# A change to a kernel

A Trainium2 kernel in Tile. Each change is traced through the code before it is run; then its result is given, and at the end why.

## The inputs

From the reference program:

~~~python
D_MODEL = 1024
BATCH = 1
SEQ = 256
DEPTH = 2
GRID_W = 64
CTX_LEN = 256
BLOCK = 128
WINDOW = 128
ROPE_THETA = 10000.0
EPS = 1e-6
NEG = -1e30
A_HEADS = 8
A_KV = 2
A_HD = 128
B_HEADS = 8
B_KV = 2
B_HD = 128
C_HEADS = 4
C_DK = 256
C_DV = 512
D_FF = 4 * D_MODEL
N_MOD = 6
A_Q = A_HEADS * A_HD
A_KVW = A_KV * A_HD
B_Q = B_HEADS * B_HD
B_KVW = B_KV * B_HD
C_QK = C_HEADS * C_DK
C_V = C_HEADS * C_DV
IN_SIZES = (A_Q, A_KVW, A_KVW, B_Q, B_KVW, B_KVW, C_QK, C_QK, C_V, C_V, D_MODEL, D_MODEL, D_MODEL)
IN_WIDTH = sum(IN_SIZES)
kernel_name = "hybrid_parallel_gqa_window_retention_dit"
_drawn_inputs = setup_inputs
def setup_inputs(seed: int = 0) -> dict:
    key = jax.random.key(seed)
    ks = jax.random.split(key, 24)
    f32 = jnp.float32
    nrm = lambda k, shape, fan: jax.random.normal(k, shape, f32) * (fan ** -0.5)
    gain = lambda k, shape: 1.0 + 0.05 * jax.random.normal(k, shape, f32)
    gamma0 = 1.0 - 2.0 ** (-5.0 - jnp.arange(C_HEADS, dtype=f32))
    base_logit = jnp.log(gamma0) - jnp.log1p(-gamma0)
    return {
        "x": jax.random.normal(ks[0], (BATCH, SEQ, D_MODEL), f32),
        "c": jax.random.normal(ks[1], (BATCH, D_MODEL), f32),
        "ctx": jax.random.normal(ks[2], (BATCH, CTX_LEN, D_MODEL), f32),
        "c_ctx": jax.random.normal(ks[3], (D_MODEL,), f32),
        "w_ada": 0.5 * nrm(ks[4], (DEPTH, D_MODEL, N_MOD * D_MODEL), D_MODEL),
        "b_ada": 0.02 * jax.random.normal(ks[5], (DEPTH, N_MOD * D_MODEL), f32),
        "norm1_g": gain(ks[6], (DEPTH, D_MODEL)),
        "norm2_g": gain(ks[7], (DEPTH, D_MODEL)),
        "w_in": nrm(ks[8], (DEPTH, D_MODEL, IN_WIDTH), D_MODEL),
        "qn_g": gain(ks[9], (DEPTH, A_HD)),
        "kn_g": gain(ks[10], (DEPTH, A_HD)),
        "sink": jax.random.normal(ks[11], (DEPTH, B_HEADS), f32),
        "ret_logit": base_logit + 0.1 * jax.random.normal(ks[12], (DEPTH, 2, C_HEADS), f32),
        "ret_norm_g": gain(ks[13], (DEPTH, C_V)),
        "w_pa": nrm(ks[14], (DEPTH, A_Q, D_MODEL), A_Q),
        "w_pb": nrm(ks[15], (DEPTH, B_Q, D_MODEL), B_Q),
        "w_pc": nrm(ks[16], (DEPTH, C_V, D_MODEL), C_V),
        "w_o": nrm(ks[17], (DEPTH, D_MODEL, D_MODEL), D_MODEL),
        "w_ff1": nrm(ks[18], (DEPTH, D_MODEL, D_FF), D_MODEL),
        "w_ff2": nrm(ks[19], (DEPTH, D_FF, D_MODEL), D_FF),
        "final_g": gain(ks[20], (D_MODEL,)),
    }
def setup_inputs(seed=0):
    import zlib
    import numpy as np
    out = dict(_drawn_inputs(seed))
    spreads = {}
    factors = {'norm1_g': 3.631,
     'qn_g': 8.0,
     'kn_g': 8.0,
     'sink': 64.0,
     'ret_norm_g': 7.444,
     'norm2_g': 3.882}
    for name, (base, spread) in spreads.items():
        noise = np.random.default_rng([zlib.crc32(name.encode()), seed]).standard_normal(out[name].shape)
        drawn = base * np.exp(spread * noise) if base else spread * noise
        out[name] = __import__('jax').numpy.asarray(drawn.astype(out[name].dtype))
    for name, factor in factors.items():
        out[name] = (out[name] * factor).astype(out[name].dtype)
    return out
~~~

## The kernel

This version passes the check below. Parts that the changes do not touch are left out, as marked.

~~~python
import numpy as np
import concourse.bass as bass
import concourse.tile as tile
from concourse import mybir
F32 = mybir.dt.float32
F32R = mybir.dt.float32r
I32 = mybir.dt.int32
AF = mybir.ActivationFunctionType
ALU = mybir.AluOpType
AX = mybir.AxisListType
P = 128
D = 1024
KT = D // P
LAT = 256
CTX = 256
TOK = LAT + CTX
DEPTH = 2
GRID_W = 64
EPS = 1e-6
NEG = -1e30
HD = 128
C_HEADS = 4
FF = 4 * D
A_Q, A_K, A_V = 0, 1024, 1280
B_Q, B_K, B_V = 1536, 2560, 2816
C_Q, C_K, C_V, C_G = 3072, 4096, 5120, 7168
G_A, G_B, G_C = 9216, 10240, 11264
N_UNITS = DEPTH * 200 + 16 + 32 + 48 + 6
RAW_BUFS = 6
AHEAD = 3
S_AHEAD = 3
NE = 4
G_STAT = 1
G_SPREAD = 3
G_MID = 2
G_AHEAD = 2
A0 = 5
EARLY = 2
STAT = 0
SPREAD = 1
WARM2 = 3
SPOT = 1
LATE = 5
S_BADA = 0
S_N1 = S_BADA + DEPTH * 48
S_N2 = S_N1 + DEPTH * 8
S_FG = S_N2 + DEPTH * 8
S_QN = S_FG + 8
S_KN = S_QN + DEPTH
S_C = S_KN + DEPTH
S_RN = S_C + 16
S_SINK = S_RN + DEPTH * 16
S_LOGIT = S_SINK + DEPTH * 8
S_N = S_LOGIT + DEPTH * 8
T_ID = 0
T_SEL = 128
T_COSA = T_SEL + 2
T_SINA, T_COSC, T_SINC = T_COSA + 256, T_COSA + 512, T_COSA + 768
T_D = T_COSA + 1024
T_N = T_D + 384
class Pair:
    def __init__(self, h, l):
        self.h, self.l = h, l
    def cols(self, a, b):
        return Pair(self.h[:, a:b], self.l[:, a:b])
class Unit:
    def __init__(self, kind, mat, layer, ks, col):
        self.desc = (kind, mat, layer, tuple(ks), col)
        self.raw = self.pair = None
        self.eng = None
        self.n = 768 if kind == "K" else 1024
class Item:
    def __init__(self, units, run, split=True, need=None):
        self.units, self.run, self.split, self.need = units, run, split, need
class Builder:
    def __init__(self, tc, stream, xT, cvec, small, tabs, out, pools):
        self.tc, self.nc = tc, tc.nc
        self.T, self.S, self.V = tc.nc.tensor, tc.nc.scalar, tc.nc.vector
        self.stream, self.xT, self.cvec, self.small_d, self.tabs_d, self.out = stream, xT, cvec, small, tabs, out
        self.pool, self.stp, self.ps, self.const = pools
        self.units = []
        self.items = []
        self.side = []
        self.now = 0
        self.forced = 0
        self.limit = 2
    def s2(self, dt=F32, shape=(128, 512), name="s2"):
        return self.pool.tile(list(shape), dt, tag="s2", name=name)
    def p4(self, shape=(128, 2, 512), name="p4"):
        return self.pool.tile(list(shape), F32R, tag="p4", name=name)
    def st(self, n, name="st"):
        return self.stp.tile([128, 8], F32, tag="st", name=name)[:, 0:n]
    def bank(self, tag, name=None):
        return self.ps.tile([128, 512], F32, tag=tag, name=name or tag)
    def pair(self, n, wide=False):
        if n == TOK or wide:
            t = self.p4(name="pair")
        else:
            t = self.s2(F32R, (128, 2, 256), name="pairs")
        return Pair(t[:, 0, 0:n], t[:, 1, 0:n])
    def split(self, pair, src, eng=None):
        self.S.activation(out=pair.h, in_=src, func=AF.Copy)
        (eng or self.V).tensor_tensor(out=pair.l, in0=src, in1=pair.h.bitcast(F32), op=ALU.subtract)
    def mm3(self, out, w, x, first, last):
        mm = self.T.matmul
        mm(out, lhsT=w.h, rhs=x.h, start=first, stop=False)
        mm(out, lhsT=w.h, rhs=x.l, start=False, stop=False)
        mm(out, lhsT=w.l, rhs=x.h, start=False, stop=last)
    def rsqrt(self, src, n, mult):
        V = self.V
# ... lines 111 to 122 left out
    def col_stats(self, sq, n, bank="S"):
        ps = self.bank(bank, "stat")
        for t in range(n // 128):
            self.T.matmul(ps[:, t:t + 1], lhsT=sq[:, t * 128:(t + 1) * 128], rhs=self.ones[:, 0:1], start=True, stop=True)
        return ps[:, 0:n // 128]
    def spread(self, r, n, bank="S"):
        dg = self.s2(name="diag")
        R = self.bank(bank, "R")
        for t in range(n // 128):
            c = slice(t * 128, (t + 1) * 128)
            self.V.tensor_scalar(out=dg[:, c], in0=self.ident, scalar1=r[:, t:t + 1], scalar2=None, op0=ALU.mult)
            self.T.matmul(R[:, c], lhsT=self.ones, rhs=dg[:, c], start=True, stop=True)
        return R
    def load_to(self, n):
        n = min(n, len(self.units))
        while self.loaded < n:
            u = self.units[self.loaded]
            u.raw = self.pool.tile([128, 1024], F32, tag="raw", name="raw")
            self.nc.sync.dma_start(out=u.raw[:, 0:u.n], in_=self.stream[self.loaded][:, 0:u.n])
            self.loaded += 1
    def split_to(self, n):
        n = min(n, len(self.units))
        while self.done < n:
            u = self.units[self.done]
            self.load_to(self.done + 1)
            if u.split:
                H, L = self.p4((128, 1024), "wh"), self.p4((128, 1024), "wl")
                u.pair = Pair(H, L)
                self.split(u.pair.cols(0, u.n), u.raw[:, 0:u.n], u.eng)
            self.done += 1
            self.load_to(self.done + RAW_BUFS)
    def push(self, fn, delay=None, cond=None):
        self.side.append((self.now + (self.delay if delay is None else delay), cond, fn))
    def side_step(self, force=False):
        for i, (t, cond, fn) in enumerate(self.side):
            if (force or t <= self.now) and (cond is None or cond()):
                del self.side[i]
                fn()
                return True
        return False
class Layers(Builder):
    def setup(self):
        nc, V, S, T = self.nc, self.V, self.S, self.T
        c = self.const
        self.small = c.tile([128, S_N], F32, name="small")
        self.tabs = c.tile([128, T_N], F32, name="tabs")
# ... lines 169 to 177 left out
        self.ones = c.tile([128, 128], F32, name="ones")
        V.memset(self.ones, 1.0)
        self.warm(26)
        self.sT = c.tile([128, 8, 32], F32, name="sT")
        V.memset(self.sT, 0.0)
        cc = self.small[:, S_C:S_C + 16]
        th = c.tile([128, 16], F32, name="th")
# ... lines 185 to 187 left out
        self.mods = [c.tile([128, 6, 8, 2], F32, name=f"mods{l}") for l in range(DEPTH)]
        self.G = [c.tile([128, 2, 8, 2], F32, name=f"G{l}") for l in range(DEPTH)]
        self.g1h = [c.tile([128, 8, 2], F32, name=f"g1h{l}") for l in range(DEPTH)]
    def warm(self, n):
        ps = self.bank("S", "warm")
        for _ in range(n):
            self.T.matmul(ps[:, 0:128], lhsT=self.ones, rhs=self.ones, start=True, stop=True)
    def load_tables(self):
        self.nc.sync.dma_start(out=self.tabs[:, T_COSA:T_N], in_=self.tabs_d[:, T_COSA:T_N])
        self.nc.sync.dma_start(out=self.small[:, S_RN:S_N], in_=self.small_d[:, S_RN:S_N])
    def setup_late(self):
        V, S, c = self.V, self.S, self.const
        self.mask = c.tile([128, 384], F32, name="mask")
# ... lines 201 to 204 left out
        self.gnh = c.tile([128, DEPTH * 16], F32, name="gnh")
        V.tensor_scalar(out=self.gnh, in0=self.small[:, S_RN:S_RN + DEPTH * 16], scalar1=0.5, scalar2=None, op0=ALU.mult)
        self.nsink = c.tile([128, DEPTH * 8], F32, name="nsink")
# ... lines 208 to 210 left out
        t = [c.tile([128, n], F32, name=f"ls{i}") for i in range(4)]
        self.lg = c.tile([128, n], F32, name="lg")
        self.nlg = c.tile([128, n], F32, name="nlg")
        self.lg256 = c.tile([128, n], F32, name="lg256")
# ... lines 215 to 228 left out
    def load_x(self):
        self.X = [self.s2(name=f"x{k}") for k in range(KT)]
        for k in range(KT):
            self.nc.sync.dma_start(out=self.X[k], in_=self.xT[k])
    def bada(self, l, md):
        return self.small[:, S_BADA + l * 48 + md * 8:S_BADA + l * 48 + md * 8 + 8]
    def ada_fine(self, l, k, units):
        T, V = self.T, self.V
        ps = self.bank("S", "adaf")
        for j, u in enumerate(units):
            for i in range(4):
                T.matmul(ps[32 * i:32 * i + 32, 0:256], lhsT=self.sT[:, 4 * j + i, :], rhs=u.raw[:, i * 256:(i + 1) * 256],
                         start=(j == 0), stop=(j == 1), tile_position=(0, 32 * i))
        cp = self.s2(name="adac")
        self.S.activation(out=cp[:, 0:256], in_=ps[:, 0:256], func=AF.Copy)
        return ps, cp
    def ada_fine_end(self, l, k, ps, cp):
        T, V = self.T, self.V
        for c in range(2):
            T.matmul(ps[:, 256 + 2 * c:258 + 2 * c], lhsT=cp[:, c * 128:(c + 1) * 128], rhs=self.sel, start=True, stop=True)
        for md in range(2):
            V.tensor_scalar(out=self.mods[l][:, md, k, :], in0=ps[:, 256 + 2 * md:258 + 2 * md], scalar1=self.bada(l, md)[:, k:k + 1],
                            scalar2=None, op0=ALU.add)
        self.ada_gain(l, 0, k)
    def ada_gain(self, l, which, k, n=2):
        o = (S_N1, S_N2)[which] + l * 8 + k
        self.V.tensor_scalar(out=self.G[l][:, which, k, 0:n], in0=self.mods[l][:, 1 + 3 * which, k, 0:n], scalar1=1.0,
                             scalar2=self.small[:, o:o + 1], op0=ALU.add, op1=ALU.mult)
    def ada_factors(self):
        self.sb = {}
        for r in range(2):
            for j in range(2):
                c, t = self.s2(name="cb"), self.s2(name="ct")
                self.nc.scalar.dma_start(out=c, in_=self.cvec[:, r, j * 512:(j + 1) * 512])
                self.S.activation(out=t, in_=c, func=AF.Tanh, scale=0.5)
                self.V.scalar_tensor_tensor(out=c, in0=t, scalar=1.0, in1=c, op0=ALU.add, op1=ALU.mult)
                self.sb[r, j] = c
    def ada_items(self, l, md):
        hold = {}
        rs = range(2) if l == 0 or md < 2 else range(1)
        def step(f, u):
            def run():
                E, V = self.nc.gpsimd, self.V
                if f == 0:
                    hold["acc"] = self.const.tile([128, 2, 2, 8], F32, tag="adaacc", name="adaacc", bufs=2)
                for r in rs:
                    for j in range(2):
                        junk = u.raw[:, j * 512:(j + 1) * 512] if r == rs[-1] else self.s2(name="junk")
                        V.scalar_tensor_tensor(out=junk, in0=u.raw[:, j * 512:(j + 1) * 512], scalar=0.5, in1=self.sb[r, j],
                                               op0=ALU.mult, op1=ALU.mult, accum_out=hold["acc"][:, r, j, f:f + 1])
                self.prefetch()
                if f == 7:
                    end()
# ... lines 282 to 296 left out
    def prefetch(self):
        n, i = 0, self.at
        while i < len(self.units) and n < AHEAD:
            n += self.units[i].split
            i += 1
        self.split_to(i)
    def acc_begin(self):
        self.acc, self.nr, self.nR = {}, {}, {}
    def acc_add(self, k, a, b):
        x, n = self.X[k][:, a:b], b - a
        if a not in self.acc:
            self.acc[a] = self.s2(name="acc")[:, 0:n]
            self.S.activation(out=self.acc[a], in_=x, func=AF.Square)
        else:
            sq = self.s2(name="sq")[:, 0:n]
            self.S.activation(out=sq, in_=x, func=AF.Square)
            self.V.tensor_tensor(out=self.acc[a], in0=self.acc[a], in1=sq, op=ALU.add)
    def norm_stat(self, a, b):
        n = b - a
        self.nr[a] = self.rsqrt(self.col_stats(self.acc[a], n), n // 128, 1.0 / D)
    def norm_spread(self, a, b):
        if a not in self.nr:
            self.norm_stat(a, b)
        if a not in self.nR:
            self.nR[a] = self.spread(self.nr[a], b - a)
        return self.nR[a]
    def make_h(self, l, which, k, a, b, n):
        V, S, R = self.V, self.S, self.nR[a]
# ... lines 325 to 336 left out
    def f_item(self, mat, l, ks, col, xs, n, evac, need=None, tag="pj"):
        u = Unit("F", mat, l, ks, col)
        def run():
            ps = self.bank(tag)
            for i in range(len(ks)):
                self.f_mm(ps, u, i, xs(i), 0, n, len(ks))
            self.prefetch()
            evac(ps[:, 0:n])
        it = Item([u], run, need=need)
        it.f = (u, len(ks), n, evac, xs)
        return it
    def f_mm(self, ps, u, i, x, a, b, nk):
        w = u.pair.cols(i * 128, (i + 1) * 128)
        self.mm3(ps[:, a:b], w, x.cols(a, b), i == 0, i == nk - 1)
    def group_item(self, its, prepare, parts, mid=None):
# ... lines 352 to 360 left out
            def prep(k, a, b):
                for c, d in parts:
                    if a <= c and d <= b and not (c == 0 and k < self.made):
                        prepare(k, c, d)
# ... lines 365 to 387 left out
    def late_item(self, l, its, evac):
        units = [u for it in its for u in it.units]
        tags = ["pj", "pj", "pj", "T", "T", "O", "pj", "pj"]
        def run():
            pss = []
            for i, it in enumerate(its):
# ... lines 394 to 398 left out
                if i == SPREAD:
                    R = self.s2(name="Rs")[:, 0:LAT]
# ... lines 401 to 409 left out
    def make_hg(self, l, k):
        S, V = self.S, self.V
        t = self.p4(name="hg")
        H, L = t[:, 0, 0:LAT + 2], t[:, 1, 0:LAT + 2]
        x, G, sh = self.X[k][:, 0:LAT], self.G[l][:, 1, k, 0:1], self.mods[l][:, 3, k, 0:1].to_broadcast([128, 2])
        S.activation(out=H[:, 0:LAT], in_=x, func=AF.Copy, scale=G)
        V.scalar_tensor_tensor(out=L[:, 0:LAT], in0=x, scalar=G, in1=H[:, 0:LAT].bitcast(F32), op0=ALU.mult, op1=ALU.subtract)
        self.split(Pair(H[:, LAT:LAT + 2], L[:, LAT:LAT + 2]), sh)
        self.hg[k] = Pair(H, L)
# ... lines 419 to 421 left out
        def run():
            with self.tc.manual_schedule():
                begin()
            self.setup_late()
            self.prefetch()
            for it, ps in zip(its, pss):
                it.f[3](ps)
            self.ada_factors()
# ... lines 430 to 496 left out
    def rope_c(self, x1, x2):
        V = self.V
        t, u = self.s2(name="rc"), self.s2(name="rc2")
        a, b = x1[:, 0:LAT], x2[:, 0:LAT]
        V.tensor_tensor(out=t[:, 0:256], in0=a, in1=self.cosC, op=ALU.mult)
        V.tensor_tensor(out=t[:, 256:512], in0=b, in1=self.sinC, op=ALU.mult)
        V.tensor_tensor(out=u[:, 0:256], in0=a, in1=self.sinC, op=ALU.mult)
        V.tensor_tensor(out=u[:, 256:512], in0=b, in1=self.cosC, op=ALU.mult)
        V.tensor_tensor(out=a, in0=t[:, 0:256], in1=t[:, 256:512], op=ALU.subtract)
        V.tensor_tensor(out=b, in0=u[:, 0:256], in1=u[:, 256:512], op=ALU.add)
    def c_head(self, l, h, nq):
        S, V, T = self.S, self.V, self.T
# ... lines 509 to 525 left out
        def g_evac(e):
            def evac(ps):
                t = self.s2(name="sg")[:, 0:nq]
                S.activation(out=t, in_=ps, func=AF.Tanh, scale=0.5)
                V.scalar_tensor_tensor(out=t, in0=t, scalar=1.0, in1=ps, op0=ALU.add, op1=ALU.mult)
                st["g"][e] = t
            return evac
        st["vt"] = [None, None]
        def v_dst(c):
            def dst(b):
                if c == 0:
                    st["vt"][b] = (self.p4((128, 2, 512), "vh"), self.p4((128, 2, 512), "vl"))
                st["v"] += 1
                H, L = st["vt"][b]
                return Pair(H[:, :, c * 256:(c + 1) * 256], L[:, :, c * 256:(c + 1) * 256])
            return dst
# ... lines 542 to 567 left out
        def pv_step(b):
            ss = self.st(2)
            pss = []
            for x in range(2):
# ... lines 572 to 574 left out
                for j in js:
                    H, L = st["vt"][j // 2]
# ... lines 577 to 588 left out
        def t_step(e):
            ps = self.bank("T", "ot")
            for tt in range(nq // 128):
                T.transpose(ps[:, tt * 128:(tt + 1) * 128], st["o"][tt][:, e * 128:(e + 1) * 128], self.ident)
            t = self.s2(name="yc")[:, 0:nq]
            c = l * 16 + h * 4 + e
            V.scalar_tensor_tensor(out=t, in0=ps[:, 0:nq], scalar=self.gnh[:, c:c + 1], in1=st["g"][e], op0=ALU.mult, op1=ALU.mult)
            p = self.pair(nq)
            self.split(p, t)
            self.yc[h * 4 + e] = p
            if e < 3:
                self.push(lambda: t_step(e + 1))
        hx = lambda i: self.h[i]
        K = range(KT)
# ... lines 603 to 607 left out
    def y_gate(self, h):
        return None if h < 2 else (lambda: self.pc01_done)
    def c_decay(self, l, h, st):
        S, V = self.S, self.V
        f, b = (l * 2 + 0) * 4 + h, (l * 2 + 1) * 4 + h
        lgf, lgb = self.lg[:, f:f + 1], self.lg[:, b:b + 1]
        LL = self.const_d.tile([128, 384], F32, tag="LL", name="LL")
        LC = self.const_d.tile([128, 384], F32, tag="LC", name="LC")
# ... lines 616 to 627 left out
    def rope_ab(self, x):
        V = self.V
        r = self.s2(name="rp")
        a = x[:, 0:LAT]
        self.nc.gpsimd.tensor_tensor(out=r[:, 0:256], in0=a, in1=self.cosA, op=ALU.mult)
        V.tensor_tensor(out=r[0:64, 256:512], in0=a[64:128], in1=self.sinA[64:128], op=ALU.mult)
        V.tensor_tensor(out=r[64:128, 256:512], in0=a[0:64], in1=self.sinA[0:64], op=ALU.mult)
        V.tensor_tensor(out=a, in0=r[:, 0:256], in1=r[:, 256:512], op=ALU.add)
    def ab_kv(self, l, br):
        S, V = self.S, self.V
        kv = {"k": [None, None], "v": [None, None]}
        def k_evac(g):
            def evac(ps):
                x = self.s2(name="kx")
                if br == "A":
                    S.activation(out=x, in_=ps, func=AF.Copy, scale=self.small[:, S_KN + l:S_KN + l + 1])
                    sq = self.s2(name="ksq")
                    S.activation(out=sq, in_=ps, func=AF.Square)
                    self.rope_ab(x)
                    self.push(lambda: k_norm(g, x, sq))
                else:
                    S.activation(out=x, in_=ps, func=AF.Copy)
                    self.rope_ab(x)
                    k_done(g, x)
            return evac
        def k_norm(g, x, sq):
            r = self.rsqrt(self.col_stats(sq, TOK, "O"), 4, 1.0 / HD)
            self.push(lambda: k_norm2(g, x, r))
        def k_norm2(g, x, r):
            R = self.spread(r, TOK, "O")
            V.tensor_tensor(out=x, in0=x, in1=R, op=ALU.mult)
            k_done(g, x)
        def k_done(g, x):
            p = self.pair(TOK)
            self.split(p, x)
            kv["k"][g] = p
        def v_dst(b):
            t = self.p4((128, 2, 2, 256), "vab")
            kv["v"][b] = Pair(t[:, 0], t[:, 1])
            return kv["v"][b]
# ... lines 668 to 672 left out
    def ab_head(self, l, br, h, nq, kv):
        S, V, T = self.S, self.V, self.T
# ... lines 675 to 678 left out
        def q_evac(ps):
            x = self.s2(name="qx")[:, 0:nq]
            if br == "A":
                S.activation(out=x, in_=ps, func=AF.Copy, scale=self.small[:, S_QN + l:S_QN + l + 1])
                st["sq"] = self.s2(name="qsq")[:, 0:nq]
                S.activation(out=st["sq"], in_=ps, func=AF.Square)
            else:
                S.activation(out=x, in_=ps, func=AF.Copy)
            self.rope_ab(x)
            st["q"] = self.pair(nq)
            self.split(st["q"], x)
            self.push(lambda: s_step(0), cond=ready)
        def s_step(b):
            if br == "A" and b == 0:
                stat = self.col_stats(st["sq"], nq, "O")
            pss = []
            if b == 0:
                for x in range(2):
                    ps = self.bank("S", "s")
                    self.mm3(ps, st["q"].cols(x * 128, (x + 1) * 128), kv["k"][g], True, True)
                    pss.append(ps)
            else:
                ps = self.bank("S", "s")
                for x in range(2):
                    tt = 2 + x
                    self.mm3(ps[:, x * 256:(x + 1) * 256], st["q"].cols(tt * 128, (tt + 1) * 128), kv["k"][g].cols(LAT, TOK), True, True)
                    pss.append(ps[:, x * 256:(x + 1) * 256])
            if br == "A" and b == 0:
                r = self.rsqrt(stat, nq // 128, 1.0 / HD)
                st["sc"] = self.st(nq // 128)
                V.tensor_scalar(out=st["sc"], in0=r, scalar1=scale, scalar2=None, op0=ALU.mult)
            nm, den = self.st(2), self.st(2)
            for x in range(2):
                if br == "B" and b == 0:
                    off = 128 if x == 0 else 0
                    V.tensor_tensor(out=pss[x][:, 0:256], in0=pss[x][:, 0:256], in1=self.mask[:, off:off + 256], op=ALU.add)
                V.tensor_reduce(out=nm[:, x:x + 1], in_=pss[x], axis=AX.X, op=ALU.max, negate=True)
            if br == "A":
                sc = st["sc"][:, 2 * b:2 * b + 2]
                V.tensor_tensor(out=nm, in0=nm, in1=sc, op=ALU.mult)
            else:
                c = l * 8 + h
                V.tensor_scalar(out=nm, in0=nm, scalar1=scale, scalar2=self.nsink[:, c:c + 1], op0=ALU.mult, op1=ALU.min)
                es = self.st(2)
                S.activation(out=es, in_=nm, func=AF.Exp, bias=self.small[:, S_SINK + c:S_SINK + c + 1])
            pt = self.s2(name="p") if b else None
            for x in range(2):
                p = pt[:, x * 256:(x + 1) * 256] if b else self.s2(name="p")
                S.activation(out=p, in_=pss[x], func=AF.Exp, bias=nm[:, x:x + 1], scale=(sc[:, x:x + 1] if br == "A" else scale),
                             accum_out=den[:, x:x + 1])
                st["p"][2 * b + x] = p
            if br == "B":
                V.tensor_tensor(out=den, in0=den, in1=es, op=ALU.add)
            V.reciprocal(out=den, in_=den)
            for x in range(2):
                p = st["p"][2 * b + x]
                S.activation(out=p, in_=p, func=AF.Copy, scale=den[:, x:x + 1])
            if b == 0 and nq == TOK:
                self.push(lambda: s_step(1))
            else:
                self.push(lambda: t_step(0))
        st["pt"] = {}
        def turn(js, n):
            ps = self.bank("T", "pt")
            for x, j in enumerate(js):
                for tt in range(n // 128):
                    src = st["p"][tt][:, j * 128:(j + 1) * 128] if tt < 2 else st["p"][tt][:, (j - 2) * 128:(j - 1) * 128]
                    T.transpose(ps[:, x * n + tt * 128:x * n + (tt + 1) * 128], src, self.ident)
            t = self.p4(name="pt")
            p = Pair(t[:, 0], t[:, 1])
            self.split(p, ps)
            for x, j in enumerate(js):
                st["pt"][j] = p.cols(x * n, (x + 1) * n)
        def t_step(i):
            if nq == TOK:
                if i == 0:
                    turn((2,), TOK)
                    turn((3,), TOK)
                    self.push(lambda: t_step(1))
                else:
                    turn((0, 1), LAT)
                    self.push(pv_step)
            else:
                turn((0, 1), LAT)
                turn((2, 3), LAT)
                self.push(pv_step)
        def pv_step():
            ps = self.bank("O", "pv")
            for j in (2, 3, 0, 1):
                p = st["pt"][j]
                n = nq if j >= 2 else LAT
                vv = kv["v"][j // 2]
                c = slice(g * 128, (g + 1) * 128)
                v = Pair(vv.h[:, j % 2, c], vv.l[:, j % 2, c])
                self.mm3(ps[:, 0:n], v, p, j == 2, j == 1)
            p = self.pair(nq)
            self.split(p, ps[:, 0:nq])
            self.yab[br][h] = p
        return self.f_item("w_in", l, range(KT), (A_Q if br == "A" else B_Q) + h * 128, lambda i: self.h[i], nq, q_evac)
    def layer(self, l):
        S, V, T = self.S, self.V, self.T
        full = l < DEPTH - 1
        nq = TOK if full else LAT
        add = self.items.extend
        K = range(KT)
        hx = lambda i: self.h[i]
        def start():
            self.hg = [None] * KT
            self.l = l
            self.yc = [None] * 16
            self.yab = {"A": [None] * 8, "B": [None] * 8}
            self.pc01_done = False
            self.y = [None] * KT
            self.gate = {}
            self.delay = 1 if full else 2
        def gate_item(name, col, m):
            def evac(ps):
                t = self.s2(name="gate")[:, 0:nq]
                S.activation(out=t, in_=ps, func=AF.Tanh, scale=0.5)
                self.gate[name, m] = t
            return self.f_item("w_in", l, K, col + m * 128, hx, nq, evac)
        def y_tile(m):
            if full:
                self.y[m] = self.s2(name="y")
            else:
                self.y[m] = self.X[m][:, LAT:TOK]
            return self.y[m]
        def pc_item(half, m):
            def evac(ps):
                if half == 0:
                    S.activation(out=y_tile(m), in_=ps, func=AF.Copy)
                    if m == 7:
                        self.pc01_done = True
                else:
                    V.tensor_tensor(out=self.y[m], in0=ps, in1=self.y[m], op=ALU.add)
                    V.scalar_tensor_tensor(out=self.y[m], in0=self.gate["c", m], scalar=1.0, in1=self.y[m], op0=ALU.add, op1=ALU.mult)
            e0 = half * 8
            return self.f_item("w_pc", l, range(e0, e0 + 8), m * 128, lambda i: self.yc[e0 + i], nq, evac,
                               need=lambda: all(self.yc[e0:e0 + 8]))
        def pab_item(br, m):
            def evac(ps):
                t = self.s2(name="pab")[:, 0:nq]
                V.scalar_tensor_tensor(out=t, in0=self.gate[br, m], scalar=1.0, in1=ps, op0=ALU.add, op1=ALU.mult)
                V.tensor_tensor(out=self.y[m], in0=self.y[m], in1=t, op=ALU.add)
                if br == "B":
                    p = self.pair(nq)
                    self.split(p, self.y[m])
                    self.y[m] = p
            return self.f_item("w_pa" if br == "A" else "w_pb", l, K, m * 128, lambda i: self.yab[br][i], nq, evac,
                               need=lambda: all(self.yab[br]))
        parts = [(0, LAT), (LAT, TOK)] if full else [(0, LAT)]
        def resid(m, ps, gain, a, b):
            for r in range(2):
                c, d = max(a, r * LAT), min(b, (r + 1) * LAT)
                if c < d:
                    V.scalar_tensor_tensor(out=self.X[m][:, c:d], in0=ps[:, c:d], scalar=gain[:, m, r:r + 1], in1=self.X[m][:, c:d],
                                           op0=ALU.mult, op1=ALU.add)
        def wo_part(m, ps, a, b):
            resid(m, ps, self.g1h[l], a, b)
            if m == 0 and a == 0:
                self.acc_begin()
            self.acc_add(m, a, b)
            if not full:
                self.make_hg(l, m)
        def wo_item(m):
            def evac(ps):
                for a, b in parts:
                    wo_part(m, ps, a, b)
            it = self.f_item("w_o", l, K, m * 128, lambda i: self.y[i], nq, evac, need=lambda: (l, 2) in self.ada_done)
            it.m = m
            return it
        C = [self.c_head(l, h, nq) for h in range(C_HEADS)]
        kvA, kvB = self.ab_kv(l, "A"), self.ab_kv(l, "B")
        qA = [self.ab_head(l, "A", h, nq, kvA) for h in range(8)]
        qB = [self.ab_head(l, "B", h, nq, kvB) for h in range(8)]
        ga, gb, gc = ([gate_item(n, c, m) for m in range(8)] for n, c in (("A", G_A), ("B", G_B), ("c", G_C)))
        pa, pb = ([pab_item(n, m) for m in range(8)] for n in "AB")
        pc = [[pc_item(i, m) for m in range(8)] for i in range(2)]
        wo = [wo_item(m) for m in range(8)]
        def prep1(k, a, b):
            if k == 0:
                self.norm_spread(a, b)
            self.make_h(l, 0, k, a, b, TOK)
        if full:
            seq1 = C[0]["kq"] + C[0]["g"][:2]
        else:
            seq1 = C[0]["kq"][:2] + kvA["kit"] + kvB["kit"]
        if l == 0:
            fine = [[Unit("AF", "w_ada", 0, range(4 * j, 4 * j + 4), k * 128) for j in range(2)] for k in range(KT)]
            cols = tuple(it.units[0].desc[4] for it in seq1)
            g1 = self.start_item(seq1, fine, [Unit("K", "w_in", 0, (k,), cols) for k in range(KT)])
        else:
            g1 = self.group_item(seq1, prep1, [(0, LAT), (LAT, TOK)])
        run0 = g1.run
        def run1():
            start()
            run0()
        g1.run = run1
        add([g1])
        seq = []
        for h in range(C_HEADS):
            s = C[h]["kq"] + C[h]["g"] + C[h]["v"]
            if h == 2:
                s = C[h]["kq"] + C[h]["g"] + pc[0] + C[h]["v"]
            seq += [it for it in s if it not in seq1]
        seq += [it for it in kvA["kit"] + kvA["vit"] + kvB["kit"] + kvB["vit"] if it not in seq1]
        for m in range(8):
            seq += [gc[m], pc[1][m]]
        if full:
            seq += [qA[0], qA[1], ga[0], qA[2], qA[3], ga[1], qA[4], qA[5], ga[2], qA[6], qA[7], ga[3], ga[4], ga[5], ga[6], ga[7]]
            seq += pa
            seq += [qB[0], qB[1], gb[0], qB[2], qB[3], gb[1], qB[4], qB[5], gb[2], qB[6], qB[7], gb[3], gb[4], gb[5], gb[6], gb[7]]
        else:
            zip2 = lambda *x: [i for t in zip(*x) for i in t]
            seq += zip2(qA, ga) + zip2(qB, pa) + gb
        if full:
            r = pb[0].run
            def with_x():
                self.load_x()
                r()
            pb[0].run = with_x
        def hooks(which):
            def spread():
                self.norm_spread(0, LAT)
                self.made = EARLY
                for k in range(EARLY):
                    self.make_h(*which, k, 0, LAT, TOK)
            return {1: lambda: self.norm_stat(0, LAT), 2: spread}
        if full:
            wo[4:] = [self.split_item(wo[4:], parts, lambda it, ps, a, b: wo_part(it.m, ps, a, b), hooks((l, 1)))]
        seq += pb + wo
        if l == 0:
            ada = [it for md in (2, 4, 3, 5) for it in self.ada_items(0, md)]
            out = []
            for i, it in enumerate(seq):
                out.append(it)
                if i >= 16 and i % 2 == 0 and ada:
                    out.append(ada.pop(0))
            assert not ada
            seq = out
        add(seq)
        hid = {}
        def ff1_out(i, src, bias=0.0):
            t = self.s2(name="rl")[:, 0:nq]
            S.activation(out=t, in_=src, func=AF.Relu, bias=bias)
            S.activation(out=t, in_=t, func=AF.Square)
            hid[i] = self.pair(nq, True)
            self.split(hid[i], t)
        def ff1_late(i, ps, R):
            t, b = self.s2(name="lt")[:, 0:LAT], self.st(1)
            V.tensor_tensor(out=t, in0=ps[:, 0:LAT], in1=R, op=ALU.mult)
            V.tensor_copy(out=b, in_=ps[:, LAT:LAT + 1])
            ff1_out(i, t, b)
        def ff1_item(c, i):
            def evac(ps):
                ff1_out(i, ps)
            return self.f_item("w_ff1", l, K, (c * 8 + i) * 128, hx, nq, evac)
        def ff2_item(c, m):
            def evac(ps):
                if c < 3:
                    resid(m, ps, self.mods[l][:, 5], 0, nq)
                else:
                    for a, b in parts:
                        ff2_part(m, ps, a, b)
            it = self.f_item("w_ff2", l, range(c * 8, c * 8 + 8), m * 128, lambda i: hid[i], nq, evac)
            it.m = m
            return it
        def ff2_part(m, ps, a, b):
            resid(m, ps, self.mods[l][:, 5], a, b)
            if m == 0 and a == 0:
                self.acc_begin()
            self.acc_add(m, a, b)
        def prep2(k, a, b):
            if k == 0:
                self.norm_spread(a, b)
            self.make_h(l, 1, k, a, b, nq)
        f1 = [[ff1_item(c, i) for i in range(8)] for c in range(4)]
        f2 = [[ff2_item(c, m) for m in range(8)] for c in range(4)]
        first = self.group_item(f1[0][:6], prep2, parts, self.ada_factors) if full else self.late_item(l, f1[0], ff1_late)
        if not full:
            for it in wo + f1[0][1:6:2]:
                pass
        seq = [first] + (f1[0][6:] if full else []) + f2[0]
        for c in range(1, 4):
            seq += f1[c] + f2[c]
        if full:
            seq[-4:] = [self.split_item(f2[3][4:], parts, lambda it, ps, a, b: ff2_part(it.m, ps, a, b), hooks((l + 1, 0)))]
        if full:
            ada = [it for md in (1, 0, 2, 4, 3, 5) for it in self.ada_items(l + 1, md)]
            out = []
            for i, it in enumerate(seq):
                out.append(it)
                if ada and i >= A0:
                    out.append(ada.pop(0))
            assert not ada
            seq = out
        add(seq)
    def finish(self):
        R = self.norm_spread(0, LAT)
        for a, b in ((0, 4), (4, 6), (6, 8)):
            t = self.pool.tile([128, 4, LAT], F32, tag="p4", name="out")
            for k in range(a, b):
                self.V.scalar_tensor_tensor(out=t[:, k - a], in0=self.X[k][:, 0:LAT], scalar=self.small[:, S_FG + k:S_FG + k + 1],
                                            in1=R[:, 0:LAT], op0=ALU.mult, op1=ALU.mult)
            self.nc.sync.dma_start(out=self.out[:, a:b], in_=t[:, 0:b - a])
    def go(self):
        self.ada_done = set()
        self.h = [None] * KT
        self.made = 0
        self.setup()
        for l in range(DEPTH):
            self.layer(l)
        for it in self.items:
            for u in getattr(it, "order", it.units):
                u.split = it.split and u.desc[0] != "AF"
                self.units.append(u)
            it.end = len(self.units)
        self.loaded = self.done = 0
        for it in self.items:
            while it.need and not it.need():
                self.forced += 1
                assert self.side_step(force=True), "a dependence that nothing meets"
            self.at = it.end
            if not hasattr(it, "order"):
                self.split_to(it.end)
            it.run()
            for _ in range(self.limit):
                if not self.side_step():
                    break
            self.now += 1
        while self.side:
            assert self.side_step(force=True)
        self.finish()
        assert self.done == len(self.units) == N_UNITS, (self.done, len(self.units))
        return [u.desc for u in self.units]
def build(nc, stream, xT, cvec, small, tabs, out):
    with tile.TileContext(nc) as tc:
        with tc.tile_pool(name="const", bufs=1) as const, tc.tile_pool(name="main", bufs=1) as pool, \
                tc.tile_pool(name="st", bufs=24) as stp, \
                tc.tile_pool(name="ps", bufs=1, space=bass.MemoryType.PSUM) as ps, \
                tc.manual_schedule(engines={mybir.EngineType.SP}):
            b = Layers(tc, stream, xT, cvec, small, tabs, out, (_Main(pool), stp, _Psum(ps), const))
            b.const_d = const
            order = b.go()
            print("forced side steps:", b.forced, "free", tile.free_sbuf_bytes_per_partition(tc))
    return order
class _Main:
    BUFS = {"s2": 27, "p4": 32, "raw": RAW_BUFS}
    def __init__(self, pool):
        self.pool = pool
    def tile(self, shape, dt, tag, name, bufs=None):
        return self.pool.tile(shape, dt, tag=tag, name=name, bufs=self.BUFS[tag])
class _Psum(_Main):
    BUFS = {"pj": 3, "S": 2, "T": 2, "O": 1}
def _tables():
    t = np.zeros((128, T_N), np.float32)
    pos = np.arange(LAT)
    row, col = (pos // GRID_W).astype(np.float32), (pos % GRID_W).astype(np.float32)
    def angles(dim):
        n = dim // 4
        inv = np.float32(10000.0) ** (-np.arange(n, dtype=np.float32) / np.float32(n))
        return np.concatenate([row[:, None] * inv, col[:, None] * inv], axis=-1).astype(np.float32).T
    a = angles(HD)
    ca, sa = np.cos(a, dtype=np.float32), np.sin(a, dtype=np.float32)
    t[:, T_COSA:T_COSA + 256] = np.concatenate([ca, ca])
    t[:, T_SINA:T_SINA + 256] = np.concatenate([sa, -sa])
    a = angles(256)
    t[:, T_COSC:T_COSC + 256] = np.cos(a, dtype=np.float32)
    t[:, T_SINC:T_SINC + 256] = np.sin(a, dtype=np.float32)
    t[:, T_D:T_D + 384] = np.arange(384)[None, :] - 128 - np.arange(128)[:, None]
    t[:, T_ID:T_ID + 128] = np.eye(128)
    for j in range(4):
        t[32 * j, T_SEL] = t[32 * j + 1, T_SEL + 1] = 1.0
    return t
def _pack(desc, ins):
    kind, mat, l, ks, col = desc
    w = ins[mat][l]
    if kind == "AT":
        return w[:, col:col + 128].T
    if kind == "K":
        r = w[ks[0] * 128:(ks[0] + 1) * 128]
        return np.concatenate([r[:, c:c + 128] for c in col] + [np.zeros((128, 256), np.float32)], axis=1)
    rows = [w[k * 128:(k + 1) * 128] for k in ks]
    if kind == "F":
        return np.concatenate([r[:, col:col + 128] for r in rows], axis=1)
    if kind == "V":
        return np.concatenate([r[:, col:col + 256] for r in rows], axis=1)
    return np.concatenate([r[:, c:c + 128] for r in rows for c in (col, 1024 + col)], axis=1)
def kernel(**ins):
    import concourse.bacc as bacc
    from concourse.bass_utils import run_bass_kernel_spmd
    ins = {k: np.asarray(v) for k, v in ins.items()}
    nc = bacc.Bacc("TRN2", target_bir_lowering=False, num_devices=1, dynamic_dma_scratch_size=1024)
    def dram(name, shape, kind="ExternalInput"):
        return nc.dram_tensor(name, shape, F32, kind=kind).ap()
    xT = np.concatenate([ins["x"][0], ins["ctx"][0]], axis=0).T.reshape(KT, P, TOK)
    tile_cols = lambda a, n: a.reshape(n, 128).T
    bc = lambda a: np.broadcast_to(a.reshape(1, -1), (128, a.size))
    cc = np.stack([tile_cols(ins["c"][0], 8), tile_cols(ins["c_ctx"], 8)], axis=2).reshape(128, 16)
    small = np.concatenate([
        tile_cols(ins["b_ada"], DEPTH * 48), tile_cols(ins["norm1_g"], DEPTH * 8), tile_cols(ins["norm2_g"], DEPTH * 8),
        tile_cols(ins["final_g"], 8), tile_cols(ins["qn_g"], DEPTH), tile_cols(ins["kn_g"], DEPTH),
        cc, tile_cols(ins["ret_norm_g"], DEPTH * 16), bc(ins["sink"]), bc(ins["ret_logit"])], axis=1)
    cvec = np.broadcast_to(np.stack([ins["c"][0], ins["c_ctx"]])[None], (128, 2, D))
    arrays = {"x_t": xT, "cvec": cvec, "small": small, "tabs": _tables()}
    order = build(nc, dram("stream", (N_UNITS, 128, 1024)), dram("x_t", xT.shape), dram("cvec", cvec.shape), dram("small", small.shape),
                  dram("tabs", arrays["tabs"].shape), dram("out", (P, KT, LAT), "ExternalOutput"))
    arrays["stream"] = np.stack([_pack(d, ins) for d in order])
    arrays = {k: np.ascontiguousarray(v) for k, v in arrays.items()}
    r = run_bass_kernel_spmd(nc, [arrays], core_ids=[0])
    return np.ascontiguousarray(r.results[0]["out"].transpose(2, 1, 0).reshape(1, LAT, D))
~~~

## The check

Each version is built for the chip and then run in the instruction-level simulator with its race detector on. The run must end, and the outputs must be finite and agree with the reference within bounds. A version can fail by a data race, a semaphore race, a deadlock, NaN or inf, wrong values, a read of memory that it has not written, or a refusal by the build. The simulator fills memory that was never written with NaN and refuses most reads of bytes that still belong to an earlier tile. Tile gives a tile its slot at its first write; tiles of one tag take their slots in the order in which the code first writes them, while other ready work may be reordered; a deadlock over slots is found when the kernel is built.

## Change 1, to the kernel above

~~~diff
--- before.py
+++ after.py
@@ -890,7 +890,7 @@
             seq += [qB[0], qB[1], gb[0], qB[2], qB[3], gb[1], qB[4], qB[5], gb[2], qB[6], qB[7], gb[3], gb[4], gb[5], gb[6], gb[7]]
         else:
             zip2 = lambda *x: [i for t in zip(*x) for i in t]
-            seq += zip2(qA, ga) + zip2(qB, pa) + gb
+            seq += zip2(qA, ga) + pa + zip2(qB, gb)
         if full:
             r = pb[0].run
             def with_x():
~~~

### Trace

1. The one hunk is in the `else` branch of `layer` (`full` false: l = 1, nq = LAT = 256). The order `zip2(qA, ga) + zip2(qB, pa) + gb` becomes `zip2(qA, ga) + pa + zip2(qB, gb)`. The same 40 items are issued. It moves the lifetimes of tags `s2` (27 slots), `p4` (32), PSUM `pj`, `S`, `T`, `O`, the `self.gate` entries, and the unit order of `stream`.

2. Weight stream. `go` fills `self.units` from `self.items` and returns `[u.desc for u in self.units]`; `kernel` packs `stream` from that `order`. The unit count stays `N_UNITS`, so weights follow their items.

3. Is `pa[0]` issued before `yab["A"]` is complete? Its `need=lambda: all(self.yab[br])` makes `go` loop on `side_step(force=True)`. The A chain per head is `s_step(0)`, `t_step(0)`, `pv_step`, each pushing the next. Only `s_step(0)` has `cond=ready`; `ready` is in the left-out lines of `ab_head`. The `kvA` items precede `qA` in both orders, and the forced steps also run pending `k_norm`/`k_norm2`. With delay 2, qA[7] at time t has `s_step` at t+2; pa[0] comes at t+2, so about three steps are forced and the assert is not reached.

4. Operands of `pab_item("A", m)`: `self.gate["A", m]` is written by ga[m], all eight before pa[0]. `self.y[m]` is `X[m][:, LAT:TOK]`, written by pc[0][m] and finished by pc[1][m], earlier in `seq`. For B: gb[0..7] all precede `seq += pb + wo`, pb waits on `all(self.yab["B"])`, and pa[m] precedes pb[m], so `y[m]` is still a tile when pa adds to it and becomes a pair only in pb. Each operand has its writer.

5. Slot pressure on `s2`. With nq = 256, `pair(nq)` takes `self.s2(F32R, (128, 2, 256), name="pairs")`, so `st["q"]` and `yab` pairs sit in `s2`, as do gates, `qx`, `qsq`, `rp`, `p`, `pab`. `X[0..7]` are `s2` tiles (`load_x`) live to `finish`: 8 slots. `self.sb` holds 4 `cb` tiles whose last readers are `ada_items`; layer 1 adds none (`if l == 0`, `if full`), so they are released. Whether `self.h[k]` is in `s2` or `p4` is in the left-out lines of `make_h`; it is live through the whole window in both orders, since qB and the gates read it.

6. A phase, shared by both orders up to ga[7]: X 8 + ga 8 + heads. At pa[0], forced completion leaves 8 + 8 + 8 `yabA` = 24. In the forced steps head 7 holds q and `qsq`, then two `p` tiles while `yab` of heads 0..5 or 0..6 exist: 8 + 8 + 7 + 4 = 27 at most, and q and `qsq` are released after the matmuls of `s_step`, which need no new `s2` slot. The old order also held qB[0]'s q before pa[0]. The new count is lower here.

7. pa[0..7] back to back: 24 + one `pab` = 25; each evac frees gate A[m]. After pa[7]'s matmuls `yabA` is released, leaving X only, 8.

8. B phase, new order: qB[0], gb[0] gives 8 + q 1 + gate 1 plus `qx`, `rp` transients. In the middle, at gb[4]: 8 + 5 gates + at most 5 head-held tiles + two `p` = about 20. At qB[7]: 8 + 7 gates + up to 7 tiles for heads 0..6 (q or `yab`; one more for a head holding two `p`) + `qx`, `rp`, q = 26; `rp` is released before q is written, giving 25. After gb[7]: 8 + 8 + 8 = 24, with one extra while a head holds two `p`. The old order at pb[0] also held 8 + 8 gb + 8 `yabB` = 24; pb's own `pab` and `y` pairs are unchanged. Peak 26 of 27 fits, provided `h` is outside `s2`; eight more tiles there would already give 32 at the old pb[0]-adjacent point gb[7], so `h` cannot be in `s2`.

9. `p4` (32): `kvA` is dead after the last A `pv_step`, now before pa[0]; `kvB` lives through qB. Each `t_step` takes two `pt` tiles until `pv_step`. Forcing takes the first eligible side entry, so at most about two heads hold four tiles; B heads are spaced two items apart as before. Prefetch still holds `AHEAD` = 3 units.

10. PSUM. `s_step` for A takes `O` (`stat`), read at once by `rsqrt`; `pv_step` takes `O` and splits it in the same call. `S`, `T` and `pj` tiles are likewise written and read within one step, so no bank is held across a forced step. Each `mm3` group starts with `start=first`.

11. Forecast. No operand loses its writer, and Tile orders the conflicting accesses. The remaining fault would be a slot deadlock on `s2`, with a margin of one to three tiles. The riskiest new access is pa[0] reading `self.yab["A"][7]` two items after qA[7]; `need=lambda: all(self.yab[br])` closes it. The version is expected to pass.

Verdict before the run: it passes the check (chance of passing: 88 in 100).

### Result

The version passed the check.

## Why change 1 passed

A near version deadlocked:

~~~text
DeadlockException: Deadlock detected!
Tile pv_17375 (needed by I-17376, InstMatmult from kernel.py::106) is waiting for a slot of tag 'O' of pool 'ps' (bufs=1); all of that tag's slots are held by pv_17359.
Tile pairs_17372 (needed by I-17373, InstActivation from kernel.py::102) is waiting for a slot of tag 's2' of pool 'main' (bufs=27); all of that tag's slots are held by gate_16794, gate_16880, gate_16954, gate_17040, gate_17105, gate_17179, gate_17244, gate_17309, pairs_16053, pairs_16153, pairs_16306, pairs_16484, pairs_16582, pairs_16760, pairs_16969, pairs_17071, pairs_17194, pairs_17259, pairs_17340, x0_7788, x1_7789, x2_7790, x3_7791, x4_7792, x5_7793, x6_7794, x7_7795.
[cut]
~~~

From that version to this one:

~~~diff
--- before.py
+++ after.py
@@ -891,5 +891,5 @@
         else:
             zip2 = lambda *x: [i for t in zip(*x) for i in t]
-            seq += zip2(qA, qB) + ga + pa + gb
+            seq += zip2(qA, ga) + pa + zip2(qB, gb)
         if full:
             r = pb[0].run
~~~

The place most likely to break is tag `s2` in the last layer. The rule comes from the code and the message: `BUFS = {"s2": 27, ...}`, and a tile keeps its slot until its last access, read or write. With nq = 256, `pair(nq)` puts q and `yab` pairs in `s2`, beside the eight X tiles and the gates.

`seq += zip2(qA, ga) + pa + zip2(qB, gb)` keeps the branches apart. At pa[0] the long-lived tiles are 8 X + 8 gates + 8 `yab["A"]` = 24. `pa` releases the gates and the A pairs before qB[0] takes a slot, and branch B then builds up to 24 again. `need=lambda: all(self.yab[br])` completes the A heads first.

The near version, `zip2(qA, qB) + ga + pa + gb`, issues all 16 heads and the eight A gates before `pa`, and B pairs stay until `pb`: up to 8 + 8 + 16 = 32. The message lists 8 `gate`, 11 `pairs` and 8 x tiles, 27 in all, with pairs_17372 waiting. Its number follows pv_17359 by the twelve matmuls of one `pv_step`, and its writer is the activation at line 102, in `split`. That tile is the output of `self.split(p, ps[:, 0:nq])` in `pv_step`, so pv_17359 keeps the single `O` slot and pv_17375 waits behind it. The gates are freed only by `pa`, which comes later. That version gives no program.

On a chip. No chip run of this version is shown, and a pass in the simulator leaves that open.

The trace in hindsight. Steps 5 to 8, the `s2` count, decided it.

Step 3, "about three steps are forced": by hand count six (not run): head 7 three, head 6 two, head 5 one.

Step 6, "`yab` of heads 0..5 or 0..6 exist": at head 7's `s_step` only heads 0..4 are done and head 6 holds two `p`; 8 + 8 + 5 + 2 + 4 is still 27.

Step 8, "would already give 32": by hand count 31, since the eighth gate is written after the matmuls of gb[7], the last readers of those `h` tiles; 31 still exceeds 27.

Step 3 rested on the left-out `ready`, steps 5 and 8 on `make_h`. The pass settles that the forced steps end and `s2` fits. The holder list names no `cb` tile, and likely no `h`.

To carry over. When items of a Tile kernel are reordered, count for each pool tag the tiles whose last access comes later in the new order, including outputs of deferred side steps, and compare the peak with that tag's `bufs`. Check which tag a helper such as `pair(n)` picks at the actual size.
